# A change to a kernel

A Trainium2 kernel in raw Bass for eight cores. Each change is traced through the code before it is run; then its result is given, and at the end why.

## The inputs

From the reference program:

~~~python
D_MODEL = 1024
BATCH = 1
SEQ = 512
DEPTH = 1
FOX_HEADS = 16
FOX_HEAD_DIM = 64
FOX_WIDTH = FOX_HEADS * FOX_HEAD_DIM
Q_BLOCK = 128
FORGET_BIAS_CENTER = 3.0
GLA_HEADS = 4
GLA_KEY_DIM = D_MODEL // 2
GLA_VAL_DIM = D_MODEL
GLA_HK = GLA_KEY_DIM // GLA_HEADS
GLA_HV = GLA_VAL_DIM // GLA_HEADS
GLA_GATE_RANK = 16
GLA_GATE_NORMALIZER = 16.0
GLA_CHUNK = 64
SPLIT_SIZES = (FOX_WIDTH, FOX_WIDTH, FOX_WIDTH, FOX_HEADS,
               GLA_KEY_DIM, GLA_KEY_DIM, GLA_VAL_DIM, GLA_GATE_RANK, GLA_VAL_DIM,
               D_MODEL, D_MODEL)
IN_COLS = int(sum(SPLIT_SIZES))
SPLIT_POINTS = tuple(int(p) for p in np.cumsum(SPLIT_SIZES)[:-1])
PEER_HEADS = 8
PEER_NKEYS = 128
PEER_N_EXPERTS = PEER_NKEYS * PEER_NKEYS
PEER_QDIM = 256
PEER_HALF = PEER_QDIM // 2
PEER_TOPK = 16
PEER_TOKEN_CHUNK = 128
ALPHA = (2.0 * DEPTH) ** 0.25
BETA = (8.0 * DEPTH) ** -0.25
LN_EPS = 1e-5
RMS_EPS = 1e-6
kernel_name = 'fox_gla_peer_deepnorm_hybrid'
def setup_inputs(seed: int = 0) -> dict:
    key = jax.random.key(seed)
    ks = jax.random.split(key, 20)
    D = D_MODEL
    def nrm(k, shape, scale):
        return jax.random.normal(k, shape, jnp.float32) * scale
    x = nrm(ks[0], (BATCH, SEQ, D), 1.0)
    col_scale = (1.0, 1.0, BETA, 1.0, 1.0, 1.0, BETA, 1.0, 1.0, 1.0, 1.0)
    col_vec = jnp.concatenate([jnp.full((n,), s, jnp.float32) for n, s in zip(SPLIT_SIZES, col_scale)])
    w_in = nrm(ks[1], (DEPTH, D, IN_COLS), D ** -0.5) * col_vec
    b_fgate = FORGET_BIAS_CENTER + nrm(ks[2], (DEPTH, FOX_HEADS), 0.5)
    w_gla_g2 = nrm(ks[3], (DEPTH, GLA_GATE_RANK, GLA_KEY_DIM), GLA_GATE_RANK ** -0.5)
    b_gla_g2 = nrm(ks[4], (DEPTH, GLA_KEY_DIM), 0.1)
    gla_norm_g = 1.0 + nrm(ks[5], (DEPTH, GLA_HV), 0.05)
    w_br_fox = nrm(ks[6], (DEPTH, FOX_WIDTH, D), FOX_WIDTH ** -0.5 * BETA)
    w_br_gla = nrm(ks[7], (DEPTH, GLA_VAL_DIM, D), GLA_VAL_DIM ** -0.5 * BETA)
    w_o = nrm(ks[8], (DEPTH, D, D), D ** -0.5 * BETA)
    ln1_g = 1.0 + nrm(ks[9], (DEPTH, D), 0.05)
    ln1_b = nrm(ks[10], (DEPTH, D), 0.02)
    peer_wq = nrm(ks[11], (DEPTH, D, PEER_HEADS * PEER_QDIM), D ** -0.5)
    peer_subkeys = nrm(ks[12], (DEPTH, PEER_HEADS, 2, PEER_NKEYS, PEER_HALF), PEER_HALF ** -0.5)
    peer_u = nrm(ks[13], (DEPTH, PEER_N_EXPERTS, D), D ** -0.5)
    peer_v = nrm(ks[14], (DEPTH, PEER_N_EXPERTS, D), BETA)
    ln2_g = 1.0 + nrm(ks[15], (DEPTH, D), 0.05)
    ln2_b = nrm(ks[16], (DEPTH, D), 0.02)
    return {'x': x, 'w_in': w_in, 'b_fgate': b_fgate, 'w_gla_g2': w_gla_g2, 'b_gla_g2': b_gla_g2,
            'gla_norm_g': gla_norm_g, 'w_br_fox': w_br_fox, 'w_br_gla': w_br_gla, 'w_o': w_o,
            'ln1_g': ln1_g, 'ln1_b': ln1_b, 'peer_wq': peer_wq, 'peer_subkeys': peer_subkeys,
            'peer_u': peer_u, 'peer_v': peer_v, 'ln2_g': ln2_g, 'ln2_b': ln2_b}
def setup_inputs(seed=0):
    import zlib
    import numpy as np
    out = dict(_drawn_inputs(seed))
    spreads = {}
    factors = {'b_gla_g2': 3.095, 'gla_norm_g': 2.897, 'ln2_b': 2.86}
    for name, (base, spread) in spreads.items():
        noise = np.random.default_rng([zlib.crc32(name.encode()), seed]).standard_normal(out[name].shape)
        drawn = base * np.exp(spread * noise) if base else spread * noise
        out[name] = __import__('jax').numpy.asarray(drawn.astype(out[name].dtype))
    for name, factor in factors.items():
        out[name] = (out[name] * factor).astype(out[name].dtype)
    return out
~~~

## The kernel

This version passes the check below. Parts that the changes do not touch are left out, as marked.

~~~python
from contextlib import ExitStack
import concourse.bass as bass
from concourse import mybir
F32 = mybir.dt.float32
F32R = mybir.dt.float32r
BF16 = mybir.dt.bfloat16
U32 = mybir.dt.uint32
ALU = mybir.AluOpType
ACT = mybir.ActivationFunctionType
AX_X = mybir.AxisListType.X
CORES = 8
P = 128
D = 1024
T = 512
OWN = T // CORES
PAST = T - OWN
TB = T // P
KD = D // P
HALF = 512
COLS = 256
PIECE = KD // 2 * COLS
FOX_HEADS, FOX_DIM = 16, 64
PAIRS = FOX_HEADS // 2
GLA_HEADS, GLA_DK, GLA_DV = 4, 128, 256
SUB = 32
SUBS = OWN // SUB
GATE_NORM = 16.0
RANK = 16
PEER_HEADS, NKEYS, TOPK = 8, 128, 16
HEAD_GROUPS = PEER_HEADS // 2
PICKS = HEAD_GROUPS * TOPK
ALPHA = 2.0 ** 0.25
LN_EPS = 1e-5
RMS_EPS = 1e-6
MASKED = -1e30
LARGEST = 3.0e38
DECAY_CAP = 1e17
KB = 1024
ORDER = [(chunk[:-1], int(chunk[-1])) for chunk in """
    gk0 gk1 gq1 gq0 fk0 fq1 fq0 fq2 fq3 fv0 gog0 gog1 gog2 gog3 fk1 gv0 gv1 gv2 gv3 fv1 zg0 zg1 fk2 zg2 zg3 bg3 bg2
    fv2 bg0 bg1 zf0 zf1 zf2 zf3 fk3 fv3 bf0 bf1 bf2 bf3 wo0 wo1 wo2 wo3 wq0 wq1 wq2 wq3 wq4 wq5 wq6 wq7""".split()]
BY_KEY, BY_ROW, WHOLE = ("gk", "fk"), ("fv",), "wq"
AT = {chunk: n for n, chunk in enumerate(ORDER)}
BY_HALVES = ("bf", "wo")
def fox_head(i, e):
    return 2 * (i - i % 2) + i % 2 + 2 * e
def pieces():
    order = []
    for name, i in ORDER:
        if name not in BY_HALVES:
            order += [(name, i, 0), (name, i, 1)]
        elif i == 0:
            order += [(name, chunk, half) for half in range(2) for chunk in range(D // COLS)]
    return order
PIECE_ORDER = pieces()
PIECES = len(PIECE_ORDER)
BEHIND = {
# ... lines 58 to 66 left out
GLA_TURN_BEFORE = 4
EXTRAS = [[(step[:-1], int(step[-1])) for step in BEHIND.get(name + str(i), "").split()] for name, i in ORDER]
def unit_of(name, i, blk=0):
    return (name, 2 * i + blk) if name in BY_KEY + BY_ROW else (name, i if name in ("wo", "wq") else i // 2)
def units():
    begun, first, last = {}, {}, {}
    for n, (name, i, half) in enumerate(PIECE_ORDER):
        for blk in range(2):
            unit = unit_of(name, i, blk)
            begun.setdefault(unit, len(begun))
            first.setdefault(unit, n)
            last[unit] = n
    return begun, first, last
UNIT, FIRST_PIECE, LAST_PIECE = units()
DONE_ORDER = sorted(UNIT, key=lambda unit: (LAST_PIECE[unit], unit[1]))
FOLD_KINDS = ("gog", "zf", "zg", "gv")
GATE_KINDS = ("bf", "bg")
ENDING = [[unit for unit in DONE_ORDER if LAST_PIECE[unit] // 2 == n] for n in range(len(ORDER))]
RING = 4
GV_END = 2 * AT["gv", 3] + 2
def behind_step(step):
    return 2 * next(n for n, steps in enumerate(EXTRAS) if (step, 0) in steps) + 2
KEY_VALUE = [n for n, (name, _, _) in enumerate(PIECE_ORDER) if name in BY_KEY + BY_ROW]
PART_OF = {n: j for j, n in enumerate(KEY_VALUE)}
KV_END = KEY_VALUE[-1] + 1
KV_NEAR_END = KEY_VALUE[-3] + 1
SPLIT = 4
AHEAD = 3
EARLIER = {("fv", 2): 1}
SPLIT_AT = [[n for n in KEY_VALUE[2:] if max(n // 2 - AHEAD - EARLIER.get(ORDER[n // 2], 0), 0) == chunk]
            for chunk in range(len(ORDER))]
ZF_END, BG_END, SCORED = (2 * max(AT[unit] for unit in AT if unit[0] == name) + 2 for name in ("zf", "bg", "fk"))
WQ_FROM, WQ_LATE = 2 * AT["wq", 0], 2 * AT["wq", 2]
ONCE = {16: 0, 20: 1, 24: 2, 28: 3, 112: 4, 116: 5, 120: 6, 124: 7, 68: 10, 72: 11, 76: 12, 200: 13, 64: 8}
ROWS_END, GATE_END, TURN_END, DIFF_END = 4, 8, 13, 14
LAST_ONES = (184, 188, 192, 200, 168, 172, 160, 164, 176, 180, 40, 44)
SLOTS = [(kb, 0, "once") for kb in ONCE]
# ... lines 104 to 113 left out
SLOT_KB = [kb for kb, _, _ in SLOTS]
def places():
    free = [since for _, since, _ in SLOTS]
    held = [None] * len(SLOTS)
    place, before = [], []
    for n in range(PIECES):
# ... lines 120 to 122 left out
            def order(s):
                kb, _, what = SLOTS[s]
                kept = kb in LAST_ONES
                barred = what == "once" or (kb <= 12 and n >= WQ_FROM) or (kept and 2 * AT["bf", 0] <= n < WQ_LATE)
                return barred, n >= WQ_LATE and not kept, free[s], s
            s = min(range(len(SLOTS)), key=order)
        place.append(s)
        before.append(held[s])
        held[s] = n
        free[s] = n + 1 - (2 * AHEAD if n in PART_OF and n > 2 * AHEAD else 0)
    return place, before
PLACE, BEFORE = places()
GATHERS = [(group, k) for group in range(HEAD_GROUPS) for k in range(TOPK)]
TILES, TILES_KB, TILE_KB = 14, 64, 8
PICKED_AT = {(0, 0): 1, (0, 1): 2, (0, 8): 3, (1, 0): 4, (2, 0): 5, (3, 0): 6}
BATCHES = [(group, first, first + 4) for group in range(HEAD_GROUPS) for first in range(0, TOPK, 4)]
APART = len(GATHERS) - 4
MOST = 4
ROUTED_FIRST = 2
ROUTE_BEFORE = {1: 2, 3: 3}
START_WARMING, WARMING = 3, 3
X1_BANK = (7, 5)
class Steps:
    def __init__(self, eng, sem):
        self.eng, self.sem, self.total = eng, sem, 0
    def did(self, instruction):
        instruction.then_inc(self.sem, 1)
        self.total += 1
        return self.total
    def then(self, instruction):
        self.did(instruction)
        self.eng.wait_ge(self.sem, self.total)
def decoder_layer(nc, xT, x_rows, x_own, key_bias, w_pieces, w_small, b_fgate, w_g2, b_g2, gla_g, ln1_cols, subkeys,
                  uv_tab, ln2_g, ln2_b, out):
    c8 = nc.dram_tensor("c8_scratch", (FOX_HEADS, T), F32).ap()
    uv_rows = uv_tab.rearrange("e (h d) -> (e h) d", h=2)
    with ExitStack() as ctx:
        ctx.enter_context(nc.allow_non_contiguous_dma(reason="small parameter loads"))
        def sem(name):
            return ctx.enter_context(nc.semaphore(name))
        origin = (nc.sbuf_base + 31) // 32 * 32
        def at(name, shape, dt, kb):
            size = 2 if dt == BF16 else 4
            for n in shape[1:]:
                size *= n
            start = origin + int(kb * KB)
            assert start + size <= 229344, (name, start + size)
            return nc.alloc_sbuf_tensor_at(name, shape, dt, offset=start)
        XRAW = at("xT_raw", [P, KD, T], F32, 0)
        FK = at("fox_kT", [P, PAIRS, T], F32, 0)
        RRAW = at("x_rows_raw", [P, TB, D], F32, 16)
        FV = at("fox_v", [P, TB, D], F32, 16)
        XH = at("xT_hi", [P, KD, T], F32R, 32)
        XL = at("xT_lo", [P, KD, T], F32R, 48)
        RH = at("x_rows_hi", [P, TB, D], F32R, 64)
        RL = at("x_rows_lo", [P, TB, D], F32R, 80)
        pr = [at(f"probs{b}", [P, T], F32, 64 + 2 * b) for b in range(2)]
        PT = [at(f"probsT{b}", [P, TB, P], F32, 68 + 2 * b) for b in range(2)]
        FS = at("foxT", [P, PAIRS, OWN], F32, 72)
        ZF = at("fox_gate", [P, D], F32, 76)
        ZG = at("gla_gate", [P, D], F32, 80)
        OG = at("out_gate", [OWN, D], F32, 84)
        GO = at("gla_rows", [OWN, D], F32, 88)
        BR = at("fox_rows_gated", [P, D], F32, 92)
        GK = at("gla_kT", [P, GLA_HEADS, T], F32, 96)
        BS = at("decay_sum", [P, GLA_HEADS, T], F32, 104)
        MG = at("gla_rows_gated", [P, D], F32, 96)
        WR = at("w_o_odd_rows", [OWN, D], F32, 100)
        gn_row = at("gla_norm_rows", [OWN, GLA_DV], F32, 92)
        squares = at("gla_squares", [OWN, D], F32, 104)
        GS = at("glaT", [P, KD, OWN], F32, 108)
# ... lines 194 to 196 left out
        AXS = at("gla_tokens", [P, GLA_HEADS, KD, OWN], F32, 112)
# ... lines 198 to 200 left out
        XS = at("x_ownT", [P, KD, OWN], F32, 184)
        BQ = at("fox_qT", [P, PAIRS, OWN], F32, 188)
        QR = at("q_rows", [P, D], F32, 192)
        GQR = at("gla_q_rows", [P, HALF], F32, 192)
# ... lines 205 to 212 left out
        ATH = at("gla_scores_hi", [P, TB, COLS], F32R, 96)
        ATL = at("gla_scores_lo", [P, TB, COLS], F32R, 100)
        cb = [at(f"c_rows{b}", [P, T], F32, 196 + 2 * b) for b in range(2)]
        ones = at("ones", [P, T], F32, 196)
        QT = at("q_tilde", [P, GLA_HEADS, OWN], F32, 200)
        QI = at("q_inter", [P, GLA_HEADS, OWN], F32, 201)
        KO = at("k_own", [P, SUBS, GLA_HEADS, OWN], F32, 202)
        fold_tmp = [at(f"fold_lo{b}", [OWN, HALF], F32, 200 + 2 * b) for b in range(2)]
        F4 = at("fold_by_4", [P, P], F32, 206.5)
        ident = at("ident", [P, P], F32, 204)
        FF = at("fold", [P, P], F32, 204.5)
# ... lines 224 to 239 left out
        ln_cols = at("ln_gain_bias_cols", [P, 2, KD], F32, 206.21875)
        MS = at("mergedT", [P, KD, OWN], F32, 32)
        XN = at("x_own_rows", [OWN, D], F32, 36)
        H1 = at("h1", [OWN, D], F32, 48)
        X1 = at("x1_rows", [P, D], F32, 52)
        X1T = at("x1T", [P, KD, OWN], F32, 56)
# ... lines 246 to 248 left out
        XA = at("x1_scaled", [P, HALF], F32, 36)
        Y = at("y", [P, HALF], F32, 38)
        stats2 = at("ln2_stats", [P, 2, 6], F32, 56)
        sk = at("subkeysT", [P, 2 * PEER_HEADS, NKEYS], F32, 24)
        PQ = [at(f"peer_q_rows{b}", [P, HALF], F32, 8 + 2 * b) for b in range(2)]
# ... lines 254 to 276 left out
        tiles = [at(f"gathered{s}", [P, 2 * D], F32, TILES_KB + TILE_KB * s) for s in range(TILES)]
        PS = [ctx.enter_context(nc.psum_tensor(f"bank{b}", [P, HALF], F32)) for b in range(8)]
        names = """
            consts_made x_first piece_first hi_first lo_first params_loaded kbias_loaded rows_loaded xh_made xl_made rh_made rl_made xs_made act_step
            dve_step misc_full misc_copied misc_folded pre_full gg_made ff_ln_made ff_min_made c8_made
            c8_stored g_abs_made g_ln_made g_min_made decay_made hi_made lo_made piece_used past_decay own_diff
            own_exp copied past_keys own_ready gq_full gq_read at_full at0_made ath_made atl_made ax_full ax_made
            fq_full bq_made s_full sneg_made exp_done p_normed t_full pt_made pv_full fox_made
            fv_made fold_lo fold_done sq_made ssq_var ssq_std gla_normed gates_ready gla_gated gt_full gs_made
            m_made mt_full ms_made wo_added h1_made z_made late_loaded x1r_full var_made std_made
            x1_made x1t_full sk_loaded qt_full qt_made sc_full sc_read best_made gate_exp idx_made gate_made gelu_made
            sel_made u_used v_used half_stats stats_shared xa_made gn_loaded ln2_loaded ln2_full ln2_made var2_made
            std2_made y_made y_stored x1t_act x1t_dve""".split()
        S = {name: sem(name) for name in names}
        x_loaded = [sem(f"x_loaded{part}") for part in range(4)]
        raw_loaded = [sem(f"raw_loaded{s}") for s in range(len(SLOTS) - len(ONCE) - 4)]
        raw_loaded += x_loaded + raw_loaded[0:len(ONCE)]
        loads_before = [0] * (len(SLOTS) - len(ONCE) - 4) + [1] * (4 + len(ONCE))
        cb_loaded = [sem(f"cb_loaded{b}") for b in range(2)]
        tile_loaded = [sem(f"tile_loaded{s}") for s in range(TILES)]
        v_loaded = [sem(f"v_loaded{s}") for s in range(len(GATHERS) - APART)]
        FOLD = {unit: n for n, unit in enumerate(u for u in DONE_ORDER if u[0] in FOLD_KINDS)}
        COPIED = {unit: n for n, unit in enumerate(u for u in DONE_ORDER if u[0] not in FOLD_KINDS + GATE_KINDS + BY_ROW)}
        GATED = {unit: n for n, unit in enumerate(u for u in DONE_ORDER if u[0] in GATE_KINDS)}
        def loaded(eng, n):
            earlier = [m for m in range(n) if PLACE[m] == PLACE[n]]
            eng.wait_ge(raw_loaded[PLACE[n]], 16 * (loads_before[PLACE[n]] + len(earlier) + 1))
        def gathered(eng, n):
            eng.wait_ge(tile_loaded[n % TILES], 16 * (n // TILES + 1))
        def gathered_v(eng, n):
            if n >= APART:
                eng.wait_ge(v_loaded[n - APART], 16)
            else:
                gathered(eng, n)
        def wait_unit(eng, unit):
            eng.wait_ge(S["piece_used"], LAST_PIECE[unit] + 1)
            return PS[UNIT[unit] % RING]
        def wait_read(eng, unit):
            name, i = unit
            if name in FOLD_KINDS:
                eng.wait_ge(S["fold_done"], FOLD[unit] + 1)
            elif name in GATE_KINDS:
                eng.wait_ge(S["m_made"], GATED[unit] + 1)
            elif name in BY_ROW:
                eng.wait_ge(S["fv_made"], i + 1)
            else:
                eng.wait_ge(S["copied"], COPIED[unit] + 1)
        block = ctx.enter_context(nc.Block())
        @block.sync
        def _(sp):
            def after(n):
# ... lines 328 to 330 left out
                if n == 2 * AT["wq", 1] + 1:
# ... lines 332 to 334 left out
                    for dst, src in ((XN[:, :], x_own), (ln_cols[:, :, :], ln1_cols)):
                        sp.dma_start(dst, src).then_inc(S["late_loaded"], 16)
                if n == PIECES - 1:
                    sp.wait_ge(S["piece_used"], max(m for m in range(PIECES) if SLOT_KB[PLACE[m]] in (0, 4)) + 1)
                    for j, src in enumerate((ln2_g, ln2_b)):
                        sp.dma_start(ln2_rows[:, j, :], src).then_inc(S["ln2_loaded"], 16)
            def load_x(part):
                k = slice(2 * part, 2 * part + 2)
                sp.dma_start(XRAW[:, k, :], xT.rearrange("(k p) t -> p k t", p=P)[:, k, :]).then_inc(x_loaded[part], 16)
            def load_first(half):
                c = slice(half * HALF, (half + 1) * HALF)
                sp.dma_start(XRAW[:, half, :], xT[half * P:(half + 1) * P, :]
                             ).then_inc(x_loaded[0] if half else S["x_first"], 16)
                sp.dma_start(raw[PLACE[0]][:, c], w_pieces[0, :, c]
                             ).then_inc(raw_loaded[PLACE[0]] if half else S["piece_first"], 16)
            for half in range(2):
                load_first(half)
            for n in range(1, PIECES):
# ... lines 353 to 363 left out
                if before in PART_OF:
                    sp.wait_ge(S["lo_made"], PART_OF[before] + 1)
                elif before is not None:
                    sp.wait_ge(S["piece_used"], before + 1)
                elif SLOTS[PLACE[n]][2] == "decay":
                    sp.wait_ge(S["decay_made"], 2 * GLA_HEADS)
# ... lines 370 to 391 left out
            sp.wait_ge(S["y_made"], 1)
            sp.dma_start(out[:, 0:HALF], Y[0:OWN, :]).then_inc(S["y_stored"], 16)
            sp.wait_ge(S["y_stored"], 32)
        CONSTS = 11 + 1 + 3 + 7 + 2 + 3
        ONES_MADE, ONE_MADE = 1, 2
        @block.gpsimd
        def _(pool):
# ... lines 399 to 405 left out
            made.did(pool.memset(maskT[:, :], 1.0))
            made.did(pool.memset(F4[:, :], 0.0))
            made.did(pool.memset(eps_col[:, :], LN_EPS))
            made.did(pool.memset(BS[:, :, OWN:OWN + 1], 0.0))
            made.then(pool.memset(ff_sum[:, OWN:OWN + 1], 0.0))
            def diagonal(m, base, cols):
                return pool.affine_select(out=m[:, :], in_=m[:, :], compare_op=ALU.not_equal, fill=1.0, base=base,
                                          pattern=[[-1, cols]], channel_multiplier=1)
            made.did(diagonal(ident, 0, P))
            for base in (0, OWN, -OWN):
                made.then(diagonal(FF, base, P))
            for base in range(-96, 97, 2 * RANK):
                made.then(diagonal(F4, base, P))
            for base in (0, OWN):
                made.then(diagonal(fold_bf, base, P))
            made.did(pool.affine_select(out=mask_bf[:, :], in_=mask_bf[:, :], compare_op=ALU.is_ge, fill=MASKED,
                                        base=0, pattern=[[-1, OWN]], channel_multiplier=1))
            made.did(pool.affine_select(out=maskT[0:OWN, :], in_=maskT[0:OWN, :], compare_op=ALU.is_ge, fill=0.0,
                                        base=0, pattern=[[1, OWN]], channel_multiplier=-1))
            made.did(pool.iota(iota[:, :], pattern=[[1, TOPK]], base=0, channel_multiplier=0,
                               allow_small_or_imprecise_dtypes=True))
            assert made.total == CONSTS
            for n, (g, k) in enumerate(GATHERS):
                if n < TILES:
                    start = TILES_KB + TILE_KB * n
                    here = [s for s, kb in enumerate(SLOT_KB) if start <= kb < start + TILE_KB]
                    last = max([m for m in range(PIECES) if PLACE[m] in here] + [KV_END])
                    pool.wait_ge(S["piece_used"], last + 1)
                else:
                    pool.wait_ge(S["v_used"], n - TILES + 1)
                if (g, k) in PICKED_AT:
                    pool.wait_ge(S["idx_made"], PICKED_AT[g, k])
                place = expert[:, g * TOPK + k:g * TOPK + k + 1]
                if n < APART:
                    pool.indirect_dma_start(out=tiles[n % TILES][:, :], out_offset=None, in_=uv_tab,
                                            in_offset=bass.IndirectOffsetOnAxis(ap=place, axis=0)
                                            ).then_inc(tile_loaded[n % TILES], 16)
                else:
                    pool.indirect_dma_start(out=tiles[n % TILES][:, 0:D], out_offset=None, in_=uv_rows,
                                            in_offset=bass.IndirectOffsetOnAxis(ap=row_of[:, 0, n - APART:n - APART + 1], axis=0)
                                            ).then_inc(tile_loaded[n % TILES], 16)
            for n in range(APART, len(GATHERS)):
                pool.indirect_dma_start(out=tiles[n % TILES][:, D:], out_offset=None, in_=uv_rows,
                                        in_offset=bass.IndirectOffsetOnAxis(ap=row_of[:, 1, n - APART:n - APART + 1], axis=0)
                                        ).then_inc(v_loaded[n - APART], 16)
        @block.scalar
        def _(act):
            steps = Steps(act, S["act_step"])
            def round_piece(n):
                loaded(act, n)
                j = PART_OF[n]
                if j >= SPLIT:
                    act.wait_ge(S["piece_used"], KEY_VALUE[j - SPLIT] + 1)
                act.activation(hi[j % SPLIT][:, :], raw[PLACE[n]][:, :], ACT.Copy).then_inc(S["hi_made"], 1)
            act.wait_ge(S["consts_made"], ONE_MADE)
            act.activation(spare[:, :], one_col[:, :], ACT.Copy)
            def round_half(half):
                c = slice(half * HALF, (half + 1) * HALF)
                if half:
                    loaded(act, 0)
                else:
                    act.wait_ge(S["piece_first"], 16)
                act.activation(hi[0][:, c], raw[PLACE[0]][:, c], ACT.Copy).then_inc(S["hi_made" if half else "hi_first"], 1)
# ... lines 469 to 480 left out
            def load_c(u):
                for e in range(2):
                    act.dma_start(cb[u % 2][e * OWN:(e + 1) * OWN, :], c8[fox_head(u, e):fox_head(u, e) + 1, :].to_broadcast([OWN, T])
                                  ).then_inc(cb_loaded[u % 2], 16)
            def evacuate(name, i):
# ... lines 486 to 495 left out
                elif name == "fq":
                    if i == 0:
                        act.wait_ge(S["gq_full"], 1)
                    act.activation(QR[:, i * HALF:(i + 1) * HALF], bank[:, :], ACT.Copy).then_inc(S["copied"], 1)
                elif name == "wo":
                    act.activation(WR[:, i * COLS:(i + 1) * COLS], bank[OWN:P, 0:COLS], ACT.Copy).then_inc(S["copied"], 1)
                elif name == "wq":
                    g, e = i // 2, i % 2
                    if g >= 2:
                        act.wait_ge(S["qt_full"], g - 1)
                    act.activation(PQ[g % 2][:, e * COLS:(e + 1) * COLS], bank[:, 0:COLS], ACT.Copy).then_inc(S["copied"], 1)
                elif name in FOLD_KINDS:
                    f = FOLD[name, i]
# ... lines 509 to 514 left out
            def extra(name, i):
# ... lines 516 to 547 left out
                elif name == "gla_scores":
                    act.wait_ge(S["at0_made"], 1)
                    act.activation(ATH[:, 1, :], PS[4][:, COLS:], ACT.Copy).then_inc(S["ath_made"], 1)
                    act.activation(ATH[:, 2:4, :], PS[5][:, :].rearrange("p (b c) -> p b c", b=2), ACT.Copy
                                   ).then_inc(S["ath_made"], 1)
# ... lines 553 to 594 left out
                elif name == "gates":
                    gate_rows, source, func = ((OG, "gog", ACT.Silu), (ZG, "zg", ACT.Sigmoid), (ZF, "zf", ACT.Sigmoid))[i]
                    act.wait_ge(S["fold_done"], FOLD[source, 1] + 1)
                    if i:
                        steps.then(act.activation(gate_rows[OWN:P, :], gate_rows[0:OWN, :], func))
                    act.activation(gate_rows[0:OWN, :], gate_rows[0:OWN, :], func).then_inc(S["gates_ready"], 1)
                elif name == "gla_turn":
# ... lines 602 to 604 left out
                elif name == "merged_turn":
                    act.wait_ge(S["mt_full"], i + 1)
                    act.activation(MS[:, 4 * i:4 * i + 4, :], PS[4 + i][:, 0:COLS].rearrange("p (k t) -> p k t", t=OWN),
                                   ACT.Copy).then_inc(S["ms_made"], 1)
                elif name == "wo_fold" and i == 0:
                    act.activation(spare[:, :], one_col[:, :], ACT.Sqrt)
                elif name == "x1":
                    act.wait_ge(S["var_made"], 1)
                    act.activation(rstd[0:OWN, :], mv[0:OWN, 1:2], ACT.Sqrt, bias=eps_col[0:OWN, 0:1]).then_inc(S["std_made"], 1)
                    act.wait_ge(S["late_loaded"], 32)
                    act.wait_ge(S["x1t_full"], 1)
                    for k in range(KD // 2):
                        act.activation(X1T[:, k, :], PS[4][:, k * OWN:(k + 1) * OWN], ACT.Identity,
                                       bias=ln_cols[:, 1, k:k + 1], scale=ln_cols[:, 0, k:k + 1]).then_inc(S["x1t_act"], 1)
                elif name == "x1_rows":
                    for half in range(2):
                        act.wait_ge(S["x1r_full"], half + 1)
                        act.activation(X1[:, half * HALF:(half + 1) * HALF], PS[X1_BANK[half]][:, :], ACT.Copy
                                       ).then_inc(S["x1_made"], 1)
                elif name == "peer_scores":
                    act.wait_ge(S["qt_full"], i + 1)
                    if i >= 2:
                        act.wait_ge(S["sc_full"], i - 1)
                    act.activation(qT[i % 2][:, :, :, :],
                                   PS[6 + i % 2][:, 0:COLS].rearrange("p (e a t) -> p e a t", e=2, t=OWN), ACT.Copy
                                   ).then_inc(S["qt_made"], 1)
            def behind(chunk):
                for unit in ENDING[chunk]:
                    evacuate(*unit)
                for e in EXTRAS[chunk]:
                    extra(*e)
# ... lines 636 to 639 left out
            def gate_exp(g):
                act.wait_ge(S["best_made"], g + 1)
                act.activation(gate[:, g, :], gate[:, g, :], ACT.Exp, accum_out=gsum[:, g:g + 1]
                               ).then_inc(S["gate_exp"], 1)
# ... lines 644 to 659 left out
            act.wait_ge(S["y_made"], 1)
            act.dma_start(out[:, HALF:D], Y[OWN:P, :]).then_inc(S["y_stored"], 16)
        @block.tensor
        def _(pe):
            BY_NUMBER = {n: unit for unit, n in UNIT.items()}
            def unit_bank(unit, piece):
                n = UNIT[unit]
                if n >= RING and FIRST_PIECE[unit] == piece:
                    before = BY_NUMBER[n - RING]
                    wait_read(pe, before)
                    if before[0] == "wo":
                        pe.wait_ge(S["wo_added"], before[1] + 1)
                return PS[n % RING]
            def by_key(n, name, i, half):
                s = PART_OF[n] % SPLIT
                for blk in range(2):
                    bank = unit_bank((name, 2 * i + blk), n)
                    for kk in range(4):
                        k, c = 4 * half + kk, slice(kk * COLS + blk * P, kk * COLS + (blk + 1) * P)
                        for part, (w, x) in enumerate(((hi, XH), (hi, XL), (lo, XH))):
                            mm = pe.matmul(bank[:, :], w[s][:, c], x[:, k, :], start=(k == 0 and part == 0),
                                           stop=(k == KD - 1 and part == 2))
                mm.then_inc(S["piece_used"], 1)
            def first_keys(n, name, i, half):
                s = PART_OF[n] % SPLIT
                for kk in range(4):
                    k = 4 * half + kk
                    pe.wait_ge(S["hi_first" if k < 2 else "hi_made"], n + 1)
                    for part, (w, x, made) in enumerate(((hi, XH, "xh_made"), (hi, XL, "xl_made"), (lo, XH, None))):
                        if made:
                            pe.wait_ge(S[made], k + 1)
                        else:
                            pe.wait_ge(S["lo_first" if k < 2 else "lo_made"], n + 1)
# ... lines 693 to 711 left out
            OPERAND = {"gq": XS, "fq": XS, "gog": XS, "zf": XS, "zg": XS, "bf": FS, "bg": GS, "wo": MS}
            def own(n, name, i, half):
                unit = unit_of(name, i)
                place = 0 if name == "wo" else i % 2 * COLS
                bank = unit_bank(unit, n)
                begins = half == 0 and (name != "bf" or FIRST_PIECE[unit] == n)
                for kk in range(4):
                    k, c = 4 * half + kk, slice(kk * COLS, (kk + 1) * COLS)
                    e = k % 2
                    stand = AXS[:, i, k, :] if name == "gv" else OPERAND[name][:, k, :]
                    mm = pe.matmul(bank[e * OWN:(e + 1) * OWN, place:place + COLS], stand, raw[PLACE[n]][:, c],
                                   start=begins and kk < 2, stop=k >= KD - 2, skip_group_check=name == "bf")
                mm.then_inc(S["piece_used"], 1)
            def own_whole(n, name, i, half):
                bank = unit_bank((name, i), n)
                for kk in range(4):
                    k, c = 4 * half + kk, slice(kk * COLS, (kk + 1) * COLS)
                    e = k % 2
                    if i == 0:
                        if k < KD // 2:
                            pe.wait_ge(S["x1t_act"], k + 1)
                        else:
                            pe.wait_ge(S["x1t_dve"], k - KD // 2 + 1)
                    mm = pe.matmul(bank[e * OWN:(e + 1) * OWN, 0:COLS], X1T[:, k, :],
                                   raw[PLACE[n]][:, c], start=k < 2, stop=k >= KD - 2)
                mm.then_inc(S["piece_used"], 1)
            def halves(bank, place, stand, moving, start=True, stop=True, skip_group_check=False):
                for e in range(2):
                    r = slice(e * OWN, (e + 1) * OWN)
                    mm = pe.matmul(bank[r, place:place + moving.shape[-1]], stand[:, r], moving, start=start, stop=stop,
                                   skip_group_check=skip_group_check)
                return mm
            def turn_queries(i, e):
                wait_read(pe, ("wq", 2 * i + e))
                for ea in (2 * e, 2 * e + 1):
                    mm = halves(PS[6 + i % 2], ea * OWN, PQ[i % 2][:, ea * P:(ea + 1) * P], FF[:, 0:OWN])
                return mm
            READY = {"gq": ("xs_made", 1), "gv": ("ax_made", TB), "bf": ("fox_made", PAIRS // 2), "bg": ("gs_made", 1)}
            def extra(name, i):
                if name == "misc":
                    pe.wait_ge(S["params_loaded"], 64)
                    pe.wait_ge(S["xh_made"], KD)
                    for k in range(KD):
                        r = slice(k % 4 * 2 * RANK, (k % 4 + 1) * 2 * RANK)
                        mm = pe.matmul(PS[4][r, :], w_misc[:, k, :], XRAW[:, k, :], start=k < 4, stop=k >= 4)
                    mm.then_inc(S["misc_full"], 1)
# ... lines 758 to 844 left out
                elif name == "gla_turn":
                    pe.wait_ge(S["gla_gated"], 1)
                    pe.wait_ge(S["sneg_made"], GLA_TURN_BEFORE - 1)
                    for k in range(KD):
                        mm = pe.transpose(PS[4][:, k * OWN:(k + 1) * OWN], GO[:, k * P:(k + 1) * P], ident[0:OWN, 0:OWN])
                    mm.then_inc(S["gt_full"], 1)
                elif name == "merged_turn":
                    pe.wait_ge(S["sneg_made"], PAIRS)
                    for rows, unit in ((MG, ("bg", i)), (BR, ("bf", i))):
                        wait_read(pe, unit)
                        for k in range(4):
                            mm = halves(PS[4 + i], k * OWN, rows[:, (4 * i + k) * P:(4 * i + k + 1) * P], FF[:, 0:OWN],
                                        start=rows is MG and k == 0, stop=rows is BR and k == 3, skip_group_check=True)
                    mm.then_inc(S["mt_full"], 1)
                elif name == "x1":
                    for b in range(2):
                        pe.wait_ge(S["m_made"], GATED["bf", b] + 1)
                    for _ in range(WARMING):
                        pe.matmul(PS[6][:, :], FF[:, :], BR[:, 0:HALF], start=True, stop=True)
                    for half in range(2):
                        pe.wait_ge(S["z_made"], half + 1)
                        for kk in range(4):
                            k = 4 * half + kk
                            mm = pe.transpose(PS[4 + half][:, kk * OWN:(kk + 1) * OWN], X1[0:OWN, k * P:(k + 1) * P],
                                              ident[0:OWN, 0:OWN])
                        mm.then_inc(S["x1t_full"], 1)
                elif name == "x1_rows":
                    for half in range(2):
                        for kk in range(4):
                            for e in range(2):
                                mm = pe.matmul(PS[X1_BANK[half]][e * OWN:(e + 1) * OWN, kk * P:(kk + 1) * P],
                                               X1T[:, 4 * half + kk, :], ident[:, :], start=True, stop=True)
                        mm.then_inc(S["x1r_full"], 1)
                elif name == "peer_scores":
                    if i == 1:
                        pe.wait_ge(S["x1_made"], 2)
                    if i >= 2:
                        pe.wait_ge(S["qt_made"], i - 1)
                    if i:
                        turn_queries(i, 0)
                    turn_queries(i, 1).then_inc(S["qt_full"], 1)
                    pe.wait_ge(S["qt_made"], i + 1)
                    pe.wait_ge(S["sk_loaded"], 16)
                    if i >= 2:
                        pe.wait_ge(S["sc_read"], i - 1)
                    else:
                        pe.wait_ge(S["x1t_dve"], KD // 2)
                    for a in range(2):
                        for e in range(2):
                            head = i + e * HEAD_GROUPS
                            mm = pe.matmul(PS[4 + i % 2][e * OWN:(e + 1) * OWN, a * NKEYS:(a + 1) * NKEYS],
                                           qT[i % 2][:, e, a, :], sk[:, 2 * head + a, :], start=True, stop=True)
                    mm.then_inc(S["sc_full"], 1)
            pe.wait_ge(S["consts_made"], ONES_MADE)
            for _ in range(START_WARMING):
                pe.matmul(PS[4][:, :], ones[:, 0:P], ones[:, :], start=True, stop=True)
            for n in range(PIECES):
# ... lines 902 to 904 left out
                elif n >= 2:
                    pe.wait_ge(S["lo_made"], PART_OF[n] + 1)
                if name == "wo" and i == 0:
                    pe.wait_ge(S["ms_made"], half + 1)
                if name == "bf" and i == 0 and half == 1:
                    pe.wait_ge(S["fox_made"], PAIRS)
# ... lines 911 to 950 left out
        def _(dve):
            steps = Steps(dve, S["dve_step"])
            def rest(n):
                j = PART_OF[n]
                dve.wait_ge(S["hi_made"], j + 1)
                dve.tensor_tensor(lo[j % SPLIT][:, :], raw[PLACE[n]][:, :], hi[j % SPLIT][:, :].bitcast(F32), ALU.subtract
                                  ).then_inc(S["lo_made"], 1)
# ... lines 958 to 968 left out
            def add_parts(unit, dst, scale=1.0):
                f = FOLD[unit]
                bank = wait_unit(dve, unit)
                dve.wait_ge(S["fold_lo"], f + 1)
                dve.scalar_tensor_tensor(out=dst, in0=bank[0:OWN, :], scalar=scale, in1=fold_tmp[f % 2][:, :], op0=ALU.mult,
                                         op1=ALU.add).then_inc(S["fold_done"], 1)
                dve.wait_ge(S["fold_done"], f + 1)
            def evacuate(name, i):
# ... lines 977 to 988 left out
                elif name in GATE_KINDS:
                    bank = wait_unit(dve, (name, i))
                    dve.wait_ge(S["gates_ready"], {"bg": 2, "bf": 3}[name])
                    rows, z = {"bg": (MG, ZG), "bf": (BR, ZF)}[name]
                    dve.tensor_tensor(rows[:, c], bank[:, :], z[:, c], ALU.mult).then_inc(S["m_made"], 1)
            def extra(name, i):
                if name == "misc_fold":
# ... lines 996 to 1008 left out
                    dve.scalar_tensor_tensor(out=ff_sum[:, OWN:], in0=ff_sum[:, OWN:], scalar=float(FOX_DIM) ** 0.5,
                                             in1=kbias[:, OWN:], op0=ALU.mult, op1=ALU.add).then_inc(S["c8_made"], 1)
                elif name == "pre":
                    for h in range(GLA_HEADS):
# ... lines 1013 to 1082 left out
                elif name == "exp":
                    b = i % 2
                    dve.wait_ge(S["exp_done"], i + 1)
                    steps.then(dve.reciprocal(rinv[b][:, :], rsum[b][:, :]))
                    dve.tensor_scalar(pr[b][:, :], pr[b][:, :], rinv[b][:, 0:1], None, ALU.mult).then_inc(S["p_normed"], 1)
                elif name == "gla_norm":
                    dve.wait_ge(S["sq_made"], GLA_HEADS)
                    dve.tensor_scalar(ssq[:, :], ssq[:, :], 1.0 / GLA_DV, RMS_EPS, ALU.mult, ALU.add).then_inc(S["ssq_var"], 1)
                    dve.wait_ge(S["ssq_std"], 1)
                    steps.then(dve.reciprocal(ssq[:, :], ssq[:, :]))
                    dve.wait_ge(S["gn_loaded"], 16)
                    for h in range(GLA_HEADS):
                        c = slice(h * GLA_DV, (h + 1) * GLA_DV)
                        dve.scalar_tensor_tensor(out=GO[:, c], in0=GO[:, c], scalar=ssq[:, h:h + 1], in1=gn_row[:, :],
                                                 op0=ALU.mult, op1=ALU.mult).then_inc(S["gla_normed"], 1)
                elif name == "gates" and i == 0:
                    dve.wait_ge(S["gla_normed"], GLA_HEADS)
                    dve.wait_ge(S["gates_ready"], 1)
                    dve.tensor_tensor(GO[:, :], GO[:, :], OG[:, :], ALU.mult).then_inc(S["gla_gated"], 1)
                elif name == "wo_fold":
                    c = slice(i * COLS, (i + 1) * COLS)
                    dve.wait_ge(S["late_loaded"], 32)
                    bank = wait_unit(dve, ("wo", i))
                    dve.scalar_tensor_tensor(out=H1[:, c], in0=XN[:, c], scalar=ALPHA, in1=bank[0:OWN, 0:COLS],
                                             op0=ALU.mult, op1=ALU.add).then_inc(S["wo_added"], 1)
                    dve.wait_ge(S["wo_added"], i + 1)
                    wait_read(dve, ("wo", i))
                    dve.tensor_tensor(H1[:, c], H1[:, c], WR[:, c], ALU.add).then_inc(S["h1_made"], 1)
                    dve.wait_ge(S["h1_made"], i + 1)
                    steps.did(dve.bn_stats(stats[0:OWN, i, :], H1[:, c]))
                elif name == "x1":
                    aggregate(stats, "var_made", OWN)
                    invert("std_made", OWN)
                    for half in range(2):
                        c = slice(half * HALF, (half + 1) * HALF)
                        dve.tensor_scalar(X1[0:OWN, c], H1[:, c], mv[0:OWN, 0:1], rstd[0:OWN, 0:1], ALU.subtract, ALU.mult
                                          ).then_inc(S["z_made"], 1)
                    dve.wait_ge(S["x1t_full"], 2)
                    for k in range(KD // 2, KD):
                        kk = k - KD // 2
                        dve.tensor_scalar(X1T[:, k, :], PS[5][:, kk * OWN:(kk + 1) * OWN], ln_cols[:, 0, k:k + 1],
                                          ln_cols[:, 1, k:k + 1], ALU.mult, ALU.add).then_inc(S["x1t_dve"], 1)
                elif name == "peer_scores" and i < ROUTED_FIRST:
                    route(i)
            def aggregate(parts, var_sem, rows=P):
                dve.wait_ge(S["dve_step"], steps.total)
                dve.bn_aggr(mv[0:rows, :], parts[0:rows, :, :].rearrange("p a s -> p (a s)")).then_inc(S[var_sem], 1)
            def invert(std_sem, rows=P):
                dve.wait_ge(S[std_sem], 1)
                steps.then(dve.reciprocal(rstd[0:rows, :], rstd[0:rows, :]))
            def route(g):
                sc = [PS[4 + g % 2][:, a * NKEYS:(a + 1) * NKEYS] for a in range(2)]
                c = cand[:, :, :].rearrange("p a b -> p (a b)")
                bv = best[:, g, :]
                def done(step):
                    dve.wait_ge(S["dve_step"], step)
                def decode(first, last, wide):
                    k, keys = slice(first, last), slice(0, wide)
                    shape = [P, last - first, wide]
                    done(steps.total)
                    dve.tensor_scalar(pos_ab[:, 0, k], pos[:, k], wide.bit_length() - 1, None, ALU.logical_shift_right)
                    steps.then(dve.tensor_scalar(pos_ab[:, 1, k], pos[:, k], wide - 1, None, ALU.bitwise_and))
                    steps.then(dve.tensor_copy(pos_f[:, :, k], pos_ab[:, :, k]))
# ... lines 1146 to 1168 left out
                def pair(wide):
                    shape = [P, wide, wide]
                    return steps.did(dve.tensor_tensor(
                        cand[:, 0:wide, 0:wide] if wide == TOPK else cand8[:, :, :],
                        top_v[:, 0, 0:wide].unsqueeze(2).to_broadcast(shape),
                        top_v[:, 1, 0:wide].unsqueeze(1).to_broadcast(shape), ALU.add))
# ... lines 1175 to 1179 left out
                if g == 0:
# ... lines 1181 to 1188 left out
                    dve.scalar_tensor_tensor(out=expert[:, 0:1], in0=top_f[:, 0, 0:1], scalar=float(NKEYS),
                                             in1=top_f[:, 1, 0:1], op0=ALU.mult, op1=ALU.add).then_inc(S["idx_made"], 1)
                    done(found8)
                    steps.did(dve.max_index(pos[:, 0:8], bv[:, 0:8], c8))
# ... lines 1193 to 1216 left out
                decode(8 if g == 0 else 0, TOPK, TOPK)
                dve.tensor_scalar(gate[:, g, :], bv, bv[:, 0:1], None, ALU.subtract).then_inc(S["best_made"], 1)
            def behind(chunk):
                name, i = ORDER[chunk]
                if (name, i) == ("fv", 0):
                    dve.wait_ge(S["rl_made"], TB)
                for unit in ENDING[chunk]:
                    evacuate(*unit)
                for e in EXTRAS[chunk]:
                    extra(*e)
# ... lines 1227 to 1230 left out
            def normalise(g):
                dve.wait_ge(S["gate_exp"], g + 1)
                steps.then(dve.reciprocal(gsum[:, g:g + 1], gsum[:, g:g + 1]))
                dve.tensor_scalar(gate[:, g, :], gate[:, g, :], gsum[:, g:g + 1], None, ALU.mult).then_inc(S["gate_made"], 1)
            def weigh(b):
                g, first, end = BATCHES[b]
# ... lines 1237 to 1247 left out
                if b >= 2:
                    before = BATCHES[b - 2]
                    dve.wait_ge(S["v_used"], before[0] * TOPK + before[2])
                shape = [P, end - first, OWN]
                dve.tensor_tensor(sel[b % 2][:, 0:end - first, :], coef[:, g, first:end].unsqueeze(2).to_broadcast(shape),
# ... lines 1253 to 1257 left out
            for half in range(2):
                r, c = slice(half * OWN, (half + 1) * OWN), slice(half * HALF, (half + 1) * HALF)
                dve.tensor_scalar(XA[r, :], X1[r, c], ALPHA, None, ALU.mult).then_inc(S["xa_made"], 1)
            for b in range(len(BATCHES)):
                if b in ROUTE_BEFORE:
# ... lines 1263 to 1276 left out
            dve.scalar_tensor_tensor(out=Y[:, :], in0=Y[:, :], scalar=rstd[:, :], in1=lb2[:, :], op0=ALU.mult,
                                     op1=ALU.add).then_inc(S["y_made"], 1)
def kernel(**inputs):
    import numpy as np
    import concourse.bacc as bacc
    from concourse.bass_utils import run_bass_kernel_spmd as run
    def arr(name):
        return np.asarray(inputs[name])[0]
# ... lines 1285 to 1310 left out
    for core in range(CORES):
# ... lines 1312 to 1320 left out
    args = [nc.dram_tensor(f"in_{name}", a.shape, mybir.dt.from_np(a.dtype), kind="ExternalInput").ap()
            for name, a in per_core[0].items()]
    out = nc.dram_tensor("out_0", (OWN, D), F32, kind="ExternalOutput").ap()
# ... lines 1324 to 1327 left out
~~~

## The check

Each version is built for the chip and then run in the instruction-level simulator with its race detector on. The run must end, and the outputs must be finite and agree with the reference within bounds. A version can fail by a data race, a semaphore race, a deadlock, NaN or inf, wrong values, a read of memory that it has not written, or a refusal by the build. The simulator fills memory that was never written with NaN and refuses most reads of bytes that still belong to an earlier tile.

## Change 1, to the kernel above

~~~diff
--- before.py
+++ after.py
@@ -142,6 +142,7 @@
 ROUTE_BEFORE = {1: 2, 3: 3}
 START_WARMING, WARMING = 3, 3
 X1_BANK = (7, 5)
+TURNED_BY_ACT = 4
 class Steps:
     def __init__(self, eng, sem):
         self.eng, self.sem, self.total = eng, sem, 0
@@ -283,7 +284,7 @@
             own_exp copied past_keys own_ready gq_full gq_read at_full at0_made ath_made atl_made ax_full ax_made
             fq_full bq_made s_full sneg_made exp_done p_normed t_full pt_made pv_full fox_made
             fv_made fold_lo fold_done sq_made ssq_var ssq_std gla_normed gates_ready gla_gated gt_full gs_made
-            m_made mt_full ms_made wo_added h1_made z_made late_loaded x1r_full var_made std_made
+            m_made mt_full ms_made odd_added h1_made z_made late_loaded x1r_full var_made std_made
             x1_made x1t_full sk_loaded qt_full qt_made sc_full sc_read best_made gate_exp idx_made gate_made gelu_made
             sel_made u_used v_used half_stats stats_shared xa_made gn_loaded ln2_loaded ln2_full ln2_made var2_made
             std2_made y_made y_stored x1t_act x1t_dve""".split()
@@ -425,6 +426,12 @@
             made.did(pool.iota(iota[:, :], pattern=[[1, TOPK]], base=0, channel_multiplier=0,
                                allow_small_or_imprecise_dtypes=True))
             assert made.total == CONSTS
+            pool.wait_ge(S["late_loaded"], 32)
+            made.then(pool.tensor_scalar(XN[:, :], XN[:, :], ALPHA, None, ALU.mult))
+            for i in range(D // COLS):
+                c = slice(i * COLS, (i + 1) * COLS)
+                wait_read(pool, ("wo", i))
+                pool.tensor_tensor(WR[:, c], XN[:, c], WR[:, c], ALU.add).then_inc(S["odd_added"], 1)
             for n, (g, k) in enumerate(GATHERS):
                 if n < TILES:
                     start = TILES_KB + TILE_KB * n
@@ -612,9 +619,9 @@
                     act.wait_ge(S["var_made"], 1)
                     act.activation(rstd[0:OWN, :], mv[0:OWN, 1:2], ACT.Sqrt, bias=eps_col[0:OWN, 0:1]).then_inc(S["std_made"], 1)
                     act.wait_ge(S["late_loaded"], 32)
-                    act.wait_ge(S["x1t_full"], 1)
-                    for k in range(KD // 2):
-                        act.activation(X1T[:, k, :], PS[4][:, k * OWN:(k + 1) * OWN], ACT.Identity,
+                    for k in range(TURNED_BY_ACT):
+                        act.wait_ge(S["x1t_full"], k // 2 + 1)
+                        act.activation(X1T[:, k, :], PS[4 + k // 2][:, k % 2 * OWN:(k % 2 + 1) * OWN], ACT.Identity,
                                        bias=ln_cols[:, 1, k:k + 1], scale=ln_cols[:, 0, k:k + 1]).then_inc(S["x1t_act"], 1)
                 elif name == "x1_rows":
                     for half in range(2):
@@ -668,7 +675,7 @@
                     before = BY_NUMBER[n - RING]
                     wait_read(pe, before)
                     if before[0] == "wo":
-                        pe.wait_ge(S["wo_added"], before[1] + 1)
+                        pe.wait_ge(S["h1_made"], before[1] + 1)
                 return PS[n % RING]
             def by_key(n, name, i, half):
                 s = PART_OF[n] % SPLIT
@@ -728,10 +735,10 @@
                     k, c = 4 * half + kk, slice(kk * COLS, (kk + 1) * COLS)
                     e = k % 2
                     if i == 0:
-                        if k < KD // 2:
+                        if k < TURNED_BY_ACT:
                             pe.wait_ge(S["x1t_act"], k + 1)
                         else:
-                            pe.wait_ge(S["x1t_dve"], k - KD // 2 + 1)
+                            pe.wait_ge(S["x1t_dve"], k - TURNED_BY_ACT + 1)
                     mm = pe.matmul(bank[e * OWN:(e + 1) * OWN, 0:COLS], X1T[:, k, :],
                                    raw[PLACE[n]][:, c], start=k < 2, stop=k >= KD - 2)
                 mm.then_inc(S["piece_used"], 1)
@@ -861,13 +868,13 @@
                         pe.wait_ge(S["m_made"], GATED["bf", b] + 1)
                     for _ in range(WARMING):
                         pe.matmul(PS[6][:, :], FF[:, :], BR[:, 0:HALF], start=True, stop=True)
-                    for half in range(2):
-                        pe.wait_ge(S["z_made"], half + 1)
-                        for kk in range(4):
-                            k = 4 * half + kk
-                            mm = pe.transpose(PS[4 + half][:, kk * OWN:(kk + 1) * OWN], X1[0:OWN, k * P:(k + 1) * P],
-                                              ident[0:OWN, 0:OWN])
-                        mm.then_inc(S["x1t_full"], 1)
+                    for k in range(KD):
+                        if k % 2 == 0:
+                            pe.wait_ge(S["z_made"], k // 2 + 1)
+                        mm = pe.transpose(PS[4 + k // 2][:, k % 2 * OWN:(k % 2 + 1) * OWN], X1[0:OWN, k * P:(k + 1) * P],
+                                          ident[0:OWN, 0:OWN])
+                        if k % 2:
+                            mm.then_inc(S["x1t_full"], 1)
                 elif name == "x1_rows":
                     for half in range(2):
                         for kk in range(4):
@@ -888,7 +895,8 @@
                     if i >= 2:
                         pe.wait_ge(S["sc_read"], i - 1)
                     else:
-                        pe.wait_ge(S["x1t_dve"], KD // 2)
+                        pe.wait_ge(S["x1t_act"], TURNED_BY_ACT)
+                        pe.wait_ge(S["x1t_dve"], KD - TURNED_BY_ACT)
                     for a in range(2):
                         for e in range(2):
                             head = i + e * HEAD_GROUPS
@@ -1101,26 +1109,21 @@
                     dve.tensor_tensor(GO[:, :], GO[:, :], OG[:, :], ALU.mult).then_inc(S["gla_gated"], 1)
                 elif name == "wo_fold":
                     c = slice(i * COLS, (i + 1) * COLS)
-                    dve.wait_ge(S["late_loaded"], 32)
                     bank = wait_unit(dve, ("wo", i))
-                    dve.scalar_tensor_tensor(out=H1[:, c], in0=XN[:, c], scalar=ALPHA, in1=bank[0:OWN, 0:COLS],
-                                             op0=ALU.mult, op1=ALU.add).then_inc(S["wo_added"], 1)
-                    dve.wait_ge(S["wo_added"], i + 1)
-                    wait_read(dve, ("wo", i))
-                    dve.tensor_tensor(H1[:, c], H1[:, c], WR[:, c], ALU.add).then_inc(S["h1_made"], 1)
+                    dve.wait_ge(S["odd_added"], i + 1)
+                    dve.tensor_tensor(H1[:, c], bank[0:OWN, 0:COLS], WR[:, c], ALU.add).then_inc(S["h1_made"], 1)
                     dve.wait_ge(S["h1_made"], i + 1)
                     steps.did(dve.bn_stats(stats[0:OWN, i, :], H1[:, c]))
                 elif name == "x1":
                     aggregate(stats, "var_made", OWN)
                     invert("std_made", OWN)
-                    for half in range(2):
-                        c = slice(half * HALF, (half + 1) * HALF)
+                    for quarter in range(4):
+                        c = slice(quarter * COLS, (quarter + 1) * COLS)
                         dve.tensor_scalar(X1[0:OWN, c], H1[:, c], mv[0:OWN, 0:1], rstd[0:OWN, 0:1], ALU.subtract, ALU.mult
                                           ).then_inc(S["z_made"], 1)
-                    dve.wait_ge(S["x1t_full"], 2)
-                    for k in range(KD // 2, KD):
-                        kk = k - KD // 2
-                        dve.tensor_scalar(X1T[:, k, :], PS[5][:, kk * OWN:(kk + 1) * OWN], ln_cols[:, 0, k:k + 1],
+                    for k in range(TURNED_BY_ACT, KD):
+                        dve.wait_ge(S["x1t_full"], k // 2 + 1)
+                        dve.tensor_scalar(X1T[:, k, :], PS[4 + k // 2][:, k % 2 * OWN:(k % 2 + 1) * OWN], ln_cols[:, 0, k:k + 1],
                                           ln_cols[:, 1, k:k + 1], ALU.mult, ALU.add).then_inc(S["x1t_dve"], 1)
                 elif name == "peer_scores" and i < ROUTED_FIRST:
                     route(i)
~~~

### Trace

1. The diff, hunk by hunk.
- Constants: `TURNED_BY_ACT = 4`.
- Names: `wo_added` becomes `odd_added`, so the semaphore count is unchanged.
- Pool: after the constants, scales XN in place by ALPHA, then adds it to four column slices of WR; touches `late_loaded`, `consts_made`, `copied`, `odd_added`.
- ACT `x1`: reads PS[4], PS[5], two blocks each, with waits on `x1t_full` 1 and 2.
- PE `unit_bank`: waits on `h1_made` where it waited on `wo_added`.
- PE `own_whole`: same limits through the constant.
- PE `x1`: transposes go to banks 4 to 7, two each; `z_made` and `x1t_full` count to 4.
- PE `peer_scores`: waits on `x1t_act` 4 and `x1t_dve` 4.
- DVE `wo_fold`: one add of bank and WR. DVE `x1`: four quarters, then reads banks 6 and 7.

2. Removed name. The printed uses of `wo_added` were the name list, `unit_bank` and `wo_fold`; all three changed. Parts of `extra`, `after` and `places` are left out; no printed line still asks for `S["wo_added"]`.

3. Pool operands. XN is `[OWN, D]` F32 at 36 KB and WR is `[OWN, D]` F32 at 100 KB, both SBUF from partition 0. The Trainium skill's page on PSUM bars GpSimd from PSUM; no operand here is in PSUM. Both operations are elementwise fp32 with equal shapes, `[64, 1024]` and `[64, 256]`. `wait_read` and `S` are in the enclosing scope.

4. Who writes XN first? The sync queue issues XN and `ln_cols`, 16 each on `late_loaded`. Pool waits for 32, the full count of both. Then `made.then(...)` increments `consts_made` and waits for its total, CONSTS + 1, before the first `tensor_tensor` reads XN. The read after write on the Q7 cores therefore has a completion wait, which the Trainium skill's GPSIMD page asks for when cores differ.

5. Does the extra increment on `consts_made` upset a wait for CONSTS? It comes from the same Pool queue, after `assert made.total == CONSTS`, and only raises the value above a threshold waited for with `wait_ge`. It is issued only once `late_loaded` is 32. All increments have the one source, and the skill's PSUM page states that GpSimd's queue is strict FIFO. Completion could still matter: the last affine selects and the iota use `did`, with no wait. Pool's own wait is for CONSTS + 1, which needs every one of them together with the scaling. A waiter at CONSTS could be satisfied early only if the scaling overtook the iota. The scaling cannot begin until XN's DMA has landed, which is issued at `n == 2 * AT["wq", 1] + 1`, long after consumers of the constants. No early meeting follows.

6. WR per slice. ACT writes `WR[:, i*256:(i+1)*256]` and increments `copied`. Pool waits `COPIED["wo", i] + 1`, then rewrites that slice. i = 0 covers columns 0 to 255, i = 2 covers 512 to 767, i = 3 covers 768 to 1023. ACT never revisits a slice. DVE waits `odd_added >= i + 1` and reads the same slice. The increments of `odd_added` come only from these four instructions in order.

7. DVE `wo_fold`. `in0=bank[0:OWN, 0:COLS]` is one PSUM tensor and WR is SBUF, both starting at partition 0. The page on PSUM allows one PSUM input, and this is one. `wait_unit` gives the bank. ACT reads partitions 64 to 127 of that bank while DVE reads 0 to 63: different quadrants, which that page lets run together. The sum is ALPHA·x + odd + even, the same terms as before.

8. The removed `dve.wait_ge(S["late_loaded"], 32)`. DVE reads `ln_cols` in `x1`. Is it still ordered behind the DMA? Pool passes `late_loaded` 32 before its first `odd_added`, and DVE waits for `odd_added`; the order is transitive. ACT keeps its own wait.

9. Bank release. A unit that follows wo in the ring waits `copied` for ACT's read and `h1_made >= i + 1` for DVE's. The only DVE bank read is now the instruction that increments `h1_made`. For wo 0 the count is 1, for wo 3 it is 4. That matches.

10. Can this chain lock? Pool needs XN and ACT's evacuation of wo. DVE formerly needed the same two before completing `h1_made`. Pool's gathers now sit behind it, but they need `idx_made`, which follows the whole of `x1` on DVE. Nothing printed that leads to wo waits on a gather.

11. Later users of these bytes. Tile 4 covers 96 to 104 KB and so covers WR. Gather 4 is issued after `idx_made`; DVE reached that after waiting `odd_added` 4 and `h1_made` 4. XA and Y at 36 and 38 KB overlap XN. DVE writes them after the same waits, and Pool's last read of XN completed at `odd_added` 4. Sync's slot choices are partly left out; Pool's accesses all end before `h1_made`, the end of the former WR reads.

12. Quarters. `z_made` q + 1 covers columns 256q to 256q + 255. PE waits `k // 2 + 1` at k = 0, 2, 4, 6, and k reads columns 128k to 128k + 127. k = 0,1 lie in quarter 0; k = 4,5 in quarter 2; k = 6,7 in quarter 3. The increments on odd k give `x1t_full` 1, 2, 3, 4 for banks 4, 5, 6, 7.

13. Readers. ACT: k = 0,1 wait for 1 on bank 4; k = 2,3 wait for 2 on bank 5. DVE: k = 4,5 wait for 3 on bank 6; k = 6,7 wait for 4 on bank 7. Each bank is finished by PE before its first read, so no shared bank and quadrant is being written. Column offsets `k % 2 * OWN` agree on both sides. These transposes do not accumulate, so a second start in a bank loses no needed sum.

14. Are banks 6 and 7 free before the transposes? Warming writes bank 6 on PE itself, and the skill says matmuls complete in program order. Bank 7 is new here. Its last earlier use is in the left-out fox lines. PE has waited `fox_made` PAIRS and `sneg_made` PAIRS before wo, and every fox row needs its scores, transposes and products finished, so the fox readers are behind those waits. Banks 4 and 5 were read into MS by ACT; PE waited `ms_made` 1 and 2 at wo's two halves.

15. Does `x1_rows` write bank 7 while DVE reads transposes 6 and 7? It has no wait of its own, and its place in BEHIND is left out. Its second half reads X1T[7], made by DVE, and no wait stands between the halves. So in the passing version `x1t_dve` 4 must already have been waited for before the whole block; `own_whole` with i = 0 does this at k = 7. The same wait now covers DVE's read of bank 7. ACT's read of bank 5 at k = 3 is covered by `x1t_act` 4 there.

16. `peer_scores`. For i = 0 the turned queries go to bank 6, last read by DVE at k = 5. `wait_read` on a wq unit comes after PE has run wq 0, which waits for all eight X1T blocks. For i = 1 bank 7 waits for `x1_made` 2. Scores into bank 4 wait for `x1t_act` 4; bank 5 at i = 1 is behind `x1_made` 2.

17. Weighing. The riskiest new access is the transpose pair into bank 7 and its overwrite by `x1_rows`, closed by `pe.wait_ge(S["x1t_dve"], k - TURNED_BY_ACT + 1)` at k = 7. Next is Pool's in-place XN and WR, closed by `made.then` and `odd_added`. No fault was found; what remains is in left-out lines, such as the fox readers of bank 7. The forecast is a pass.

Verdict before the run: it passes the check (chance of passing: 88 in 100).

### Result

The version passed the check. It also gave the right result on a Trainium2 chip.

## Why change 1 passed

A near version failed with a data race:

~~~text
PsumBankConflict: PSUM bank conflict (core 0): Activation READ(bank4) and the earlier PE WRITE(bank4) both use PSUM bank 4, partitions 0-31, and nothing orders them: the earlier instruction is PE instruction #1287 and engine Activation is only synchronized with PE instructions through #1285.
Prior Instruction I-2729 :  PE Matmult out=[dt.float32@bank4_set+192:[[512, 128], [1, 64]]] in=[dt.float32@ident_154_set:[[128, 64], [1, 64]], dt.float32@x1_rows_179_set+384:[[1024, 64], [1, 128]]] start_tensor_calc=True stop_tensor_calc=True is_transpose=True tile_size=(64, 128) tile_position=(0, 0)  update:S[x1t_full]++1
[cut]
~~~

From that version to this one:

~~~diff
--- before.py
+++ after.py
@@ -143,5 +143,5 @@
 START_WARMING, WARMING = 3, 3
 X1_BANK = (7, 5)
-TURNED_BY_ACT = 5
+TURNED_BY_ACT = 4
 class Steps:
     def __init__(self, eng, sem):
@@ -622,5 +622,5 @@
                     for k in range(TURNED_BY_ACT):
                         act.wait_ge(S["x1t_full"], k // 2 + 1)
-                        act.activation(X1T[:, k, :], PS[4 + k // 4][:, k % 4 * OWN:(k % 4 + 1) * OWN], ACT.Identity,
+                        act.activation(X1T[:, k, :], PS[4 + k // 2][:, k % 2 * OWN:(k % 2 + 1) * OWN], ACT.Identity,
                                        bias=ln_cols[:, 1, k:k + 1], scale=ln_cols[:, 0, k:k + 1]).then_inc(S["x1t_act"], 1)
                 elif name == "x1_rows":
@@ -872,5 +872,5 @@
                         if k % 2 == 0:
                             pe.wait_ge(S["z_made"], k // 2 + 1)
-                        mm = pe.transpose(PS[4 + k // 4][:, k % 4 * OWN:(k % 4 + 1) * OWN], X1[0:OWN, k * P:(k + 1) * P],
+                        mm = pe.transpose(PS[4 + k // 2][:, k % 2 * OWN:(k % 2 + 1) * OWN], X1[0:OWN, k * P:(k + 1) * P],
                                           ident[0:OWN, 0:OWN])
                         if k % 2:
@@ -1123,7 +1123,6 @@
                                           ).then_inc(S["z_made"], 1)
                     for k in range(TURNED_BY_ACT, KD):
-                        kk = k - KD // 2
                         dve.wait_ge(S["x1t_full"], k // 2 + 1)
-                        dve.tensor_scalar(X1T[:, k, :], PS[5][:, kk * OWN:(kk + 1) * OWN], ln_cols[:, 0, k:k + 1],
+                        dve.tensor_scalar(X1T[:, k, :], PS[4 + k // 2][:, k % 2 * OWN:(k % 2 + 1) * OWN], ln_cols[:, 0, k:k + 1],
                                           ln_cols[:, 1, k:k + 1], ALU.mult, ALU.add).then_inc(S["x1t_dve"], 1)
                 elif name == "peer_scores" and i < ROUTED_FIRST:
~~~

The easiest place to break is PE's transpose output against its readers. Each wait on `x1t_full` releases two blocks, so a bank may hold no more than the two blocks that one count covers. `PS[4 + k // 2][:, k % 2 * OWN:(k % 2 + 1) * OWN]` gives exactly that: count 1 frees bank 4, count 2 bank 5, count 3 bank 6, count 4 bank 7. A reader never touches a bank that PE is still filling.

The near version used `PS[4 + k // 4][:, k % 4 * OWN:(k % 4 + 1) * OWN]` with the same waits. Blocks 0 to 3 then shared bank 4. Its message shows PE writing `bank4_set+192`, which is 3 · 64 (k = 3), from `x1_rows_179_set+384`, which is 3 · 128, while ACT reads bank 4 ordered only through PE instruction #1285. The write is #1287, two later, so the reader is ACT's k = 0 or k = 1, the two reads of bank 4 that `x1t_full` 1, raised at k = 1, releases. The columns are disjoint. The rule comes from the Trainium skill's PSUM page and the message agrees: two engines must be ordered per bank and 32-partition quadrant, not per address.

`TURNED_BY_ACT = 4` also gives ACT banks 4 and 5 and DVE banks 6 and 7, so neither shares a bank with the other.

The trace in hindsight. The forecast was right. Steps 12 and 13 decided it: the counts of `x1t_full` are matched to whole banks, and "Each bank is finished by PE before its first read" is exactly what the near version lacked. On recounting, one clause is false: step 5 says that XN's DMA is issued long after the consumers of the constants, yet `eps_col`, `ident` and `FF` are still read in `x1` and `turn_queries`, which run later. Its conclusion holds, because the extra increment comes after all the others from the same strict FIFO queue and can only raise the count. Step 14 rests partly on left-out lines, the earlier users of bank 7, and says so itself. Step 15 infers the place of `x1_rows` from the passing version, since BEHIND is not printed. Steps 10 and 11 lean on left-out parts of `places` and the sync queue. The pass settles those doubts for the simulator's detector, and the chip run gave the right result.

To carry over. When a change makes the semaphore count finer on data that one engine writes to PSUM and another reads, check that each count covers every write still to come in that bank and quadrant that is not itself ordered behind the read, not only the columns being read.
